# A change to a kernel

A Trainium2 kernel in Tile for eight cores. Each change is traced through the code before it is run; then its result is given, and at the end why.

## The inputs

From the reference program:

~~~python
D_MODEL = 1024
BATCH = 1
SEQ = 1024
DEPTH = 2
N_MIXERS = 2
N_A_LAYERS = (DEPTH + 1) // 2
N_B_LAYERS = DEPTH // 2
RMS_EPS = 1e-6
LRU_WIDTH = D_MODEL
LRU_HEADS = 4
LRU_BLOCK = LRU_WIDTH // LRU_HEADS
CONV_WIDTH = 4
LRU_C = 8.0
RWKV_HEAD = 64
RWKV_HEADS = D_MODEL // RWKV_HEAD
DECAY_LORA = 64
AAA_LORA = 64
GATE_LORA = 128
RWKV_GN_EPS = 64e-5
MEM_LEN = 256
MEM_HEADS = 4
MEM_HEAD_DIM = D_MODEL // MEM_HEADS
D_FF = 4 * D_MODEL
kernel_name = "hybrid_rglru_rwkv7_memxattn"
~~~

The reference program's inputs, by name, type and shape, before any split over the cores:

~~~text
x: bfloat16 [1, 1024, 1024]
mem: bfloat16 [1, 256, 1024]
ln_gains: bfloat16 [2, 6, 1024]
mem_norm: bfloat16 [1024]
a_conv_w: bfloat16 [1, 4, 1024]
a_conv_b: bfloat16 [1, 1024]
a_w_in: bfloat16 [1, 1024, 2048]
a_b_in: bfloat16 [1, 2048]
a_gate_w: bfloat16 [1, 2, 4, 256, 256]
a_gate_b: bfloat16 [1, 2, 4, 256]
a_lambda: bfloat16 [1, 1024]
a_w_out: bfloat16 [1, 1024, 1024]
a_b_out: bfloat16 [1, 1024]
b_mu: bfloat16 [1, 6, 1024]
b_w_rkv: bfloat16 [1, 3, 1024, 1024]
b_w0: bfloat16 [1, 1024]
b_w1: bfloat16 [1, 1024, 64]
b_w2: bfloat16 [1, 64, 1024]
b_a0: bfloat16 [1, 1024]
b_a1: bfloat16 [1, 1024, 64]
b_a2: bfloat16 [1, 64, 1024]
b_g1: bfloat16 [1, 1024, 128]
b_g2: bfloat16 [1, 128, 1024]
b_k_k: bfloat16 [1, 1024]
b_k_a: bfloat16 [1, 1024]
b_r_k: bfloat16 [1, 16, 64]
b_gn_g: bfloat16 [1, 1024]
b_gn_b: bfloat16 [1, 1024]
b_w_o: bfloat16 [1, 1024, 1024]
c_w_q: bfloat16 [2, 1024, 1024]
c_w_kv: bfloat16 [2, 1024, 2048]
c_w_o: bfloat16 [2, 1024, 1024]
m_w_up: bfloat16 [2, 1024, 4096]
m_w_down: bfloat16 [2, 4096, 1024]
~~~

## The kernel

This version passes the check below. Parts that the changes do not touch are left out, as marked.

~~~python
import math
from contextlib import ExitStack
import ml_dtypes
import numpy as np
import concourse.bass as bass
from concourse import mybir
from concourse.libnrt import PhysicalAddress, get_dma_mask_from_physical
from concourse.replica_groups import logical_to_physical_core_id
BF = mybir.dt.bfloat16
F = mybir.dt.float32
ALU = mybir.AluOpType
ACT = mybir.ActivationFunctionType
AX = mybir.AxisListType
GROUPS = [list(range(8))]
EPS = 1e-6
DECAY_C = math.exp(-0.5)
STOP = None
R_LN, R_MEMN, R_CW, R_CB, R_BIN, R_GB, R_LAM, R_BOUT, R_MU = 0, 12, 13, 17, 18, 20, 22, 23, 24
R_KK, R_KA, R_RK, R_GNG, R_GNB = 30, 31, 32, 33, 34
NROW = 35
NA = 24
def input_shard_spec():
    hd = ("core_a", "core_b")
    return {
        "mem": (None, "hbm", None),
        "c_w_q": (None, None, hd),
        "c_w_o": (None, hd, None),
    }
def _consts():
    i = np.arange(128)
    s, t = i[:, None], i[None, :]
    ident = (s == t).astype(np.float32)
# ... lines 33 to 36 left out
    for l in range(7):
        b = 1 << l
        lev.append(((s // (2 * b) == t // (2 * b)) & ((s // b) % 2 == 0) & ((t // b) % 2 == 1)).astype(np.float32) * sgn)
    tri = incl - (s <= 63).astype(np.float32)
    edge = np.zeros((128, 8), np.float32)
# ... lines 42 to 44 left out
    sel16[np.arange(1024) // 64, np.arange(1024)] = 1.0
    return np.concatenate([ident, bd, m4] + lev[1:] + [lev[0], tri, edge, sel16], 1).astype(ml_dtypes.bfloat16)
def kernel(tc, ins, outs):
    nc = tc.nc
    out = outs[0]
    V, S, P, T = nc.vector, nc.scalar, nc.gpsimd, nc.tensor
    pid = nc.partition_id()
    cst_np = _consts()
    cst_d = nc.inline_tensor(cst_np, name="kconsts")
    def bc3(ap, n):
        return ap.unsqueeze(2).broadcast_to([ap.shape[0], ap.shape[1], n])
    def coll(o, i, **kw):
        with tc.collective(replica_groups=GROUPS, shared_outs=[o], sems=1) as cc:
            (r,) = cc.sems
            inc = cc.remote_dma_broadcast_einops(o, i, remote_sem=r, **kw)
            cc.wait_inc(r, inc, acquire=[o])
    NRING = 12
# ... lines 62 to 69 left out
    ):
        l0es = inner.enter_context(ExitStack())
        l0p = l0es.enter_context(tc.sbuf_pool(name="l0", bufs=1))
        EP = {}
        def bank(name, dt=F, w=512):
            return ps.tile([128, w], dt, tag="b1", bufs=8, name=name)
        def pair(name):
            return [bank(name + "0"), bank(name + "1")]
        def K(ins):
            tc.keep_in_program_order(ins)
            return ins
        gb = {}
        specs = []
        def stat(w, c0, nch):
            v = w.rearrange("(k p) n -> p k n", p=128)
            for c in range(nch):
                specs.append(("s", v, c0 + c * 256))
        def mov(w, nch):
            v = w.rearrange("(c k p) n -> c p k n", p=128, k=2)
            for c in range(nch):
                specs.append(("m", v[c], 0))
        hcol = (pid // 2) * 256
        def pre_w(l):
            kvv = ins["c_w_kv"][l].rearrange("(k p) n -> p k n", p=128)
            specs.append(("d", kvv, 0))
            specs.append(("d", kvv, 1024))
            stat(ins["c_w_q"][l], 0, 1)
            mov(ins["c_w_o"][l], 1)
        names = {}
        def mark(n):
            names[n] = len(specs)
        mark("u"); stat(ins["a_w_in"][0], 1024, 4)
        mark("gate")
        for g in range(2):
            specs.append(("s", ins["a_gate_w"][0, g].rearrange("h (i p) j -> p (h i) j", p=128), 0))
        mark("y"); stat(ins["a_w_in"][0], 0, 4)
        mark("pre0"); pre_w(0)
        specs.append(("gain", "a1", ins["ln_gains"][0, 1, :]))
        mark("wout"); mov(ins["a_w_out"][0], 4)
        specs.append(("gain", "a3", ins["ln_gains"][0, 3, :]))
        specs.append(("gain", "a5", ins["ln_gains"][0, 5, :]))
        mark("up0"); stat(ins["m_w_up"][0], 0, 16)
        mark("dn0"); mov(ins["m_w_down"][0], 16)
        mark("lora"); specs.append(("lora", None, 0))
        mark("l2"); specs.append(("l2", None, 0))
        specs.append(("gain", "gnb", ins["b_gn_b"][0, :]))
        specs.append(("gain", "gng", ins["b_gn_g"][0, :]))
        specs.append(("gain", "b1", ins["ln_gains"][1, 1, :]))
        mark("k"); stat(ins["b_w_rkv"][0, 1], 0, 4)
        mark("r"); stat(ins["b_w_rkv"][0, 0], 0, 4)
        specs.insert(len(specs) - 3, ("hold", "x1", 0))
        mark("v"); mov(ins["b_w_rkv"][0, 2], 4)
        mark("g2"); specs.append(("g2", None, 0))
        mark("pre1"); pre_w(1)
        mark("wo"); mov(ins["b_w_o"][0], 4)
        specs.append(("gain", "b3", ins["ln_gains"][1, 3, :]))
        specs.append(("gain", "b5", ins["ln_gains"][1, 5, :]))
        mark("up1"); stat(ins["m_w_up"][1], 0, 16)
        mark("dn1"); mov(ins["m_w_down"][1], 16)
# ... lines 129 to 133 left out
        HOLD = {}
        def may_load(i):
            n = len(loaded)
            if n >= len(specs):
                return False
            if specs[n][0] == "hold":
                return specs[n][1] in HOLD
            if n in extra:
                return extra[n] in EP
            live = sum(1 for m in range(i, n) if m not in extra and loaded[m] is not None)
            return live < NRING - 1
        def load_next():
            i = len(loaded)
            kind, v, c0 = specs[i]
            if kind == "hold":
                src = HOLD[v]
                tk = cp.tile([1, 8], BF, name="ticket")
                K(nc.sync.dma_start(tk[:], src))
                loaded.append(None)
                return
            if kind == "gain":
                g = (l0p if v[0] == "a" else cp).tile([128, 1024], BF, name=f"gb_{v}")
                nc.sync.dma_start(g[:], c0.unsqueeze(0).broadcast_to([128, 1024]))
                gb[v] = g
                loaded.append(None)
                return
            if i in extra:
                t = EP[extra[i]].tile([128, 2048], BF, name=f"w{i}")
            else:
                t = ring.tile([128, 2048], BF, tag="ring", name=f"w{i}")
# ... lines 164 to 183 left out
            elif kind == "g2":
                nc.sync.dma_start(t[:, 0:1024], ins["b_g2"][0])
            loaded.append(t)
        def W(name, c=0):
            i = names[name] + c + (1 if name == "r" and c > 0 else 0)
            while may_load(i):
                load_next()
            return loaded[i]
        def Ws(name, c=0):
            return W(name, c)[:].rearrange("p (k n) -> p k n", k=8)
        def Wm(name, c=0):
            return W(name, c)[:].rearrange("p (k n) -> p k n", k=2)
        x0 = l0p.tile([128, 1024], BF, name="x0")
        nc.sync.dma_start(x0[:], ins["x"][0, bass.ds(pid * 128, 128), :])
        xh = l0p.tile([128, 1024], BF, name="xh")
        nc.sync.dma_start(xh[0:3, :], ins["x"][0, bass.ds((pid * 128 + 1021) % 1024, 3), :])
        cst = cp.tile([128, cst_np.shape[1]], BF, name="cst")
        identt = cp.tile([128, 128], BF, name="identt")
        nc.sync.dma_start(identt[:], cst_d[:, 0:128])
        ident = identt[:]
        bdm = cst[:, 128:256]
# ... lines 205 to 210 left out
        prm = cp.tile([128, 1024], BF, name="prm")
        prb = cp.tile([128, 1024], BF, name="prb")
        V.memset(prm[:], 0.0)
        def prow(eng, r, src):
            t, r = (prm, r) if r < NA else (prb, r - NA)
            eng.dma_start(t[r : r + src.shape[0], :], src)
        A, SY = nc.scalar, nc.sync
# ... lines 218 to 225 left out
        mem_t = l0p.tile([128, 1024], BF, name="mem_t")
# ... lines 227 to 237 left out
        def mkcols(t, n, nm):
            pcp = bank("pcp", BF, 1024)
            for j in range(8):
                T.transpose(pcp[:, j * 128 : (j + 1) * 128], t[:, j * 128 : (j + 1) * 128], ident)
            c = cp.tile([128, 8, n], F, name=nm)
            V.tensor_copy(out=c[:], in_=pcp[:].rearrange("p (j r) -> p j r", j=8)[:, :, 0:n])
            colt[nm] = c
        mkcols(prm, NA, "colsA")
        def loc(r):
            return (colt["colsA"], r) if r < NA else (colt["colsB"], r - NA)
        def col(r):
            t, r = loc(r)
            return t[:, :, r]
        def c1(r, j):
            t, r = loc(r)
            return t[:, j, r : r + 1]
        def oneh(r, n):
            r = r if r < NA else r - NA
            return ident[:, r : r + 1].broadcast_to([128, n])
        mhalf = cp.tile([128, 1], F, name="mhalf")
        V.memset(mhalf[:], -0.5)
        msk8 = cp.tile([128, 8], F, name="msk8")
        V.memset(msk8[:], 1.0)
        V.memset(msk8[:, 0:1], 0.0)
        msk = cp.tile([128, 1], F, name="msk")
        V.tensor_copy(out=msk[:], in_=msk8[:, bass.ds(pid, 1)])
        def small(name, w=1):
            return ap_.tile([128, w], F, name=name)
        def sumsq(src, out_ap):
            junk = ap_.tile([128, 1024], BF, name="junk", bufs=1)
            S.activation(out=junk[0 : src.shape[0], 0 : src.shape[1]], in_=src, func=ACT.Square, scale=1.0 / 32, accum_out=out_ap)
            return junk
        def warm(dst, n, dep=None):
            w = ident if dep is None else dep
            for _ in range(n):
                K(T.matmul(dst[:], lhsT=w, rhs=prm[:, 0:512], start=True, stop=True, skip_group_check=True))
        def rstd1(ss_ap, name, np_=128):
            v = small("v_" + name)
            V.tensor_scalar(out=v[0:np_, :], in0=ss_ap, scalar1=EPS, scalar2=None, op0=ALU.add)
            r = small("r_" + name)
            P.tensor_tensor(out=r[0:np_, :], in0=v[0:np_, :], in1=mhalf[0:np_, :], op=ALU.pow)
            return r, v
        def transpose_g(xb, grow, dst):
            for h in range(2):
                pt = bank("ptr", BF, 512)
                for jj in range(4):
                    j = 4 * h + jj
                    T.transpose(pt[:, jj * 128 : (jj + 1) * 128], xb[:, j * 128 : (j + 1) * 128], ident)
                p3 = pt[:].rearrange("p (j t) -> p j t", j=4)
                if h == 0:
                    V.tensor_tensor(out=dst[:, 0:4, :], in0=p3, in1=bc3(col(grow)[:, 0:4], 128), op=ALU.mult)
                else:
                    for jj in range(4):
                        S.activation(out=dst[:, 4 + jj, :], in_=p3[:, jj, :], func=ACT.Copy, scale=c1(grow, 4 + jj))
        def post(tps, gname, x_in, name, eps=None, nwarm=7):
            tg = ap_.tile([128, 1024], F, name="tg", bufs=1)
            ss = small("ss_" + name, 2)
            sl = [slice(0, 512), slice(512, 1024)]
            sumsq(tps[0][:], ss[:, 0:1])
            V.tensor_tensor(out=tg[:, sl[0]], in0=tps[0][:], in1=gb[gname][:, sl[0]], op=ALU.mult)
            junk = sumsq(tps[1][:], ss[:, 1:2])
            v = small("v_" + name)
            V.tensor_scalar(out=v[:], in0=ss[:, 0:1], scalar1=ss[:, 1:2], scalar2=EPS if eps is None else eps[:], op0=ALU.add, op1=ALU.add)
            r = small("r_" + name)
            P.tensor_tensor(out=r[:], in0=v[:], in1=mhalf[:], op=ALU.pow)
            V.tensor_tensor(out=tg[:, sl[1]], in0=tps[1][:], in1=gb[gname][:, sl[1]], op=ALU.mult)
            if nwarm:
                wb = bank("wb")
                warm(wb, nwarm, junk[:, 0:128])
            xb = rp.tile([128, 1024], BF, name="xb")
            for h in range(2):
                sl = slice(h * 512, (h + 1) * 512)
                V.scalar_tensor_tensor(out=xb[:, sl], in0=tg[:, sl], scalar=r[:], in1=x_in[:, sl], op0=ALU.mult, op1=ALU.add)
            def full():
                xn = rp.tile([128, 1024], F, name="xn")
                K(V.scalar_tensor_tensor(out=xn[:], in0=tg[:], scalar=r[:], in1=x_in[:], op0=ALU.mult, op1=ALU.add))
                return xn
            return xb, full
        def prenorm(x, grow, dst, name, nwarm=0):
            ss = small("ss_" + name, 2)
            for h in range(2):
                sl = slice(h * 512, (h + 1) * 512)
                junk = sumsq(x[:, sl], ss[:, h : h + 1])
            v = small("v_" + name)
            V.tensor_scalar(out=v[:], in0=ss[:, 0:1], scalar1=ss[:, 1:2], scalar2=EPS, op0=ALU.add, op1=ALU.add)
            if nwarm:
                warm(bank("wb"), nwarm, junk[:, 0:128])
            r = small("r_" + name)
            P.tensor_tensor(out=r[:], in0=v[:], in1=mhalf[:], op=ALU.pow)
            xs = ap_.tile([128, 1024], BF, name="xs", bufs=1)
            for h in range(2):
                sl = slice(h * 512, (h + 1) * 512)
                V.tensor_scalar(out=xs[:, sl], in0=x[:, sl], scalar1=r[:], scalar2=None, op0=ALU.mult)
            transpose_g(xs, grow, dst)
        def proj_tok(lhs, wname, nk, p, bias_row=None, tail=2):
            nch = nk // 2
            for c in range(nch - tail):
                w = Wm(wname, c)
                for kk in range(2):
                    k = 2 * c + kk
                    for hh in range(2):
                        T.matmul(p[hh][:], lhsT=lhs[:, k, :], rhs=w[:, kk, hh * 512 : (hh + 1) * 512], start=(k == 0), stop=False)
            for hh in range(2):
                for c in range(nch - tail, nch):
                    w = Wm(wname, c)
                    for kk in range(2):
                        k = 2 * c + kk
                        T.matmul(p[hh][:], lhsT=lhs[:, k, :], rhs=w[:, kk, hh * 512 : (hh + 1) * 512],
                                 start=(k == 0), stop=(k == nk - 1 and bias_row is None))
                if bias_row is not None:
                    T.matmul(p[hh][:], lhsT=bias_row[:], rhs=prm[:, hh * 512 : (hh + 1) * 512], start=False, stop=True)
        def proj_ch(rhs, wname, p, chunks=range(4)):
            for c in chunks:
                w = Ws(wname, c)
                for jj in range(2):
                    j = 2 * c + jj
                    o = (j % 4) * 128
                    for k in range(8):
                        T.matmul(p[j // 4][:, o : o + 128], lhsT=w[:, k, jj * 128 : (jj + 1) * 128], rhs=rhs[:, k, :], start=(k == 0), stop=(k == 7))
        def q4(b_):
            return b_[:].rearrange("p (a b) -> p a b", a=4)
        def dump(t):
            nc.sync.dma_start(out[0, 0:128, :], t)
        memT = cp.tile([128, 8, 128], BF, name="memT")
        def attn_pre(l):
            n = f"pre{l}"
            wk, wv, wq, wo = Ws(n, 0), Ws(n, 1), Ws(n, 2), Wm(n, 3)
            pkv = bank("pkv")
            for i, w in enumerate((wk, wv)):
# ... lines 367 to 369 left out
            kv = ap_.tile([128, 4, 128], BF, name="kv", bufs=1)
            S.copy(out=kv[:], in_=pkv[:].rearrange("p (a b) -> p a b", a=4))
            wqT = ap_.tile([128, 2, 1024], BF, name="wqT", bufs=1)
            for d in range(2):
                pq = bank("pq", BF, 1024)
                for k in range(8):
                    T.transpose(pq[:, k * 128 : (k + 1) * 128], wq[:, k, d * 128 : (d + 1) * 128], ident)
                S.copy(out=wqT[:, d, :], in_=pq[:])
            mv = ap_.tile([128, 2048], BF, name="mv", bufs=1)
            for hh in range(2):
                pm = bank("pm")
                for kk in range(4):
                    k = hh * 4 + kk
                    for d in range(2):
                        T.matmul(pm[:, kk * 128 : (kk + 1) * 128], lhsT=wqT[:, d, k * 128 : (k + 1) * 128], rhs=kv[:, d, :], start=(d == 0), stop=(d == 1))
                S.copy(out=mv[:, hh * 512 : (hh + 1) * 512], in_=pm[:])
            for h in range(2):
                pv = bank("pv")
                for d in range(2):
                    T.matmul(pv[:], lhsT=kv[:, 2 + d, :], rhs=wo[:, d, h * 512 : (h + 1) * 512], start=(d == 0), stop=(d == 1))
                S.copy(out=mv[:, 1024 + h * 512 : 1024 + (h + 1) * 512], in_=pv[:])
            return mv
        def attn_ag(mv, agp):
            agm = agp.tile([128, 8, 1024], BF, name="agm")
            agv = agp.tile([128, 8, 1024], BF, name="agv")
            with tc.collective(replica_groups=GROUPS, shared_outs=[agm[:], agv[:]], sems=2) as cc:
                incs = []
                for half, o in ((0, agm), (1, agv)):
                    incs.append(cc.remote_dma_broadcast_einops(o[:], mv[:, half * 1024 : (half + 1) * 1024], remote_sem=cc.sems[half], repeat="R p f -> S p R f"))
                cc.wait_inc(cc.sems[0], incs[0], acquire=[agm[:]])
                cc.wait_inc(cc.sems[1], incs[1], acquire=[agv[:]])
            return agm, agv
        TP = [None]
        FIN = [None]
        def attention(xgT, xb, agm, agv, name, nwarm):
# ... lines 405 to 408 left out
            V.tensor_scalar(out=rsc[:], in0=r[:], scalar1=1.0 / 16, scalar2=None, op0=ALU.mult)
            sc = pair("sc")
            warm(sc[0], nwarm)
            pb = TP[0].tile([128, 4, 256], BF, name="pb", bufs=1)
            pT = TP[0].tile([128, 8, 128], BF, name="pT", bufs=1)
            c = pair("cps")
            for b in range(2):
                for k in range(8):
# ... lines 417 to 437 left out
        def mlp(xgT, xb, l, name):
# ... lines 439 to 444 left out
            h = TP[0].tile([128, 32, 128], BF, name="hmid", bufs=1)
            for b in range(8):
# ... lines 447 to 453 left out
                rl = TP[0].tile([128, 512], BF, name="rl", bufs=2)
# ... lines 455 to 459 left out
        def tail_block(xb, full, l, agm, agv):
            with tc.sbuf_pool(name=f"tail{l}", bufs=1, reuse_waits="tile") as tp_:
                TP[0] = tp_
                return tail_body(xb, full, l, agm, agv)
        def tail_body(xb, full, l, agm, agv):
            pfx = "ab"[l]
            xgT = TP[0].tile([128, 8, 128], BF, name="xgT", bufs=2)
# ... lines 467 to 473 left out
            xgT = TP[0].tile([128, 8, 128], BF, name="xgT", bufs=2)
# ... lines 475 to 482 left out
        with tc.sbuf_pool(name="lru", bufs=1, reuse_waits="tile") as lp:
            hnT = lp.tile([128, 8, 132], BF, name="hnT")
            prenorm(x0, 0, hnT[:, :, 3:131], "x0")
            ssh = small("ssh")
            junk = ap_.tile([128, 1024], BF, name="junk", bufs=1)
# ... lines 488 to 494 left out
            cv = lp.tile([128, 8, 128], BF, name="cv")
            dgs = {}
            u = lp.tile([128, 8, 132], BF, name="u")
            def conv(b):
                pc = bank("pc")
                for jj in range(4):
                    j = 4 * b + jj
                    for tp in range(4):
                        T.matmul(pc[:, jj * 128 : (jj + 1) * 128], lhsT=dgs[j // 2][:, j % 2, tp, :], rhs=u[:, j, tp : tp + 128], start=(tp == 0), stop=False)
                    T.matmul(pc[:, jj * 128 : (jj + 1) * 128], lhsT=prm[:, j * 128 : (j + 1) * 128], rhs=oneh(R_CB, 128), start=False, stop=True)
                V.tensor_copy(out=cv[:, 4 * b : 4 * b + 4, :], in_=pc[:].rearrange("p (a b) -> p a b", a=4))
            for c in range(4):
# ... lines 507 to 516 left out
                dg = dgs[c] = lp.tile([128, 2, 4, 128], BF, name="dg", tag="dg", bufs=3)
# ... lines 518 to 522 left out
            spc = lp.tile([128, 8], F, name="spc")
            K(S.activation(out=spc[:], in_=col(R_LAM), func=ACT.Softplus, scale=-1.0))
            V.tensor_scalar(out=spc[:], in0=spc[:], scalar1=-4.0, scalar2=None, op0=ALU.mult)
            la = lp.tile([128, 8, 128], F, name="la")
            ib = lp.tile([128, 8, 128], F, name="ib")
            a = lp.tile([128, 8, 128], F, name="a")
            az = lp.tile([128, 8, 128], F, name="az")
            hl = lp.tile([128, 8, 128], F, name="hl")
            Ac = lp.tile([128, 8, 128], F, name="Ac")
            P.memset(az[:], 0.0)
            pay = lp.tile([128, 2, 8], F, name="pay")
            wr, wi = Ws("gate", 0), Ws("gate", 1)
            def gate(w, g, b):
                pg = bank("pgt")
                for jj in range(4):
                    j = 4 * b + jj
                    h, jt = j // 2, j % 2
                    o = jj * 128
                    for it in range(2):
                        T.matmul(pg[:, o : o + 128], lhsT=w[:, 2 * h + it, jt * 128 : (jt + 1) * 128], rhs=cv[:, 2 * h + it, :], start=(it == 0), stop=False)
                    T.matmul(pg[:, o : o + 128], lhsT=prm[:, j * 128 : (j + 1) * 128], rhs=oneh(R_GB + g, 128), start=False, stop=True)
                return pg[:].rearrange("p (a b) -> p a b", a=4)
# ... lines 545 to 567 left out
            y = lp.tile([128, 8, 128], BF, name="y")
# ... lines 569 to 579 left out
            rc = lp.tile([128, 8, 16], F, name="rc")
# ... lines 581 to 586 left out
            D0 = lp.tile([128, 8, 9], F, name="D0")
            D1 = lp.tile([128, 8, 9], F, name="D1")
# ... lines 589 to 592 left out
            SC = lp.tile([128, 8, 9], F, name="SC")
            fl = lambda t: t[:].rearrange("p a b -> p (a b)")
            V.tensor_tensor_scan(out=fl(SC), data0=fl(D0), data1=fl(D1), initial=0.0, op0=ALU.mult, op1=ALU.add)
            car = lp.tile([128, 8], F, name="car")
            V.tensor_copy(out=car[:].unsqueeze(2), in_=SC[:, :, bass.ds(pid, 1)])
            hy = lp.tile([128, 8, 128], BF, name="hy")
            for j in range(8):
                V.scalar_tensor_tensor(out=hy[:, j, :], in0=Ac[:, j, :], scalar=car[:, j : j + 1], in1=hl[:, j, :], op0=ALU.mult, op1=ALU.add)
            selbo = lp.tile([128, 128], BF, name="selbo")
# ... lines 602 to 621 left out
        with tc.sbuf_pool(name="rwP", bufs=1, reuse_waits="tile") as pp_:
            PERS = ("AR", "Bc", "Kc", "vc", "bvt", "gt", "Wr", "Bt", "Kt", "dgm", "dg2")
            cur = [None]
            def bt(name, shape=(128, 8, 128), dt=BF):
                return (pp_ if name in PERS else cur[0]).tile(list(shape), dt, name=name)
            with tc.sbuf_pool(name="rwA", bufs=1, reuse_waits="tile") as lp:
# ... lines 628 to 751 left out
                AR = bt("AR", (128, 8, 2, 128))
# ... lines 753 to 798 left out
            with tc.sbuf_pool(name="rwB", bufs=1, reuse_waits="tile") as lp:
                cur[0] = lp
                TT = bt("TT", (128, 16, 512))
# ... lines 802 to 816 left out
                with tc.sbuf_pool(name="rwI", bufs=1, reuse_waits="tile") as ip:
                    ident4 = ident.unsqueeze(1).broadcast_to([128, 4, 128])
                    Ta, Tb, Pc, Nc = {}, {}, {}, {}
                    for g in range(4):
                        g4 = slice(4 * g, 4 * g + 4)
                        Ta[g] = ip.tile([128, 4, 3, 128], BF, name="Ta", tag="Ta", bufs=4)
                        Tb[g] = ip.tile([128, 4, 3, 128], BF, name="Tb", tag="Tb", bufs=4)
                        pq = Pi[:, g4, :]
                        V.tensor_tensor(out=pq, in0=TT[:, g4, 0:128], in1=lm0.unsqueeze(1).broadcast_to([128, 4, 128]), op=ALU.mult)
                        pn = bank("pn")
                        T.matmul(pn[:], lhsT=ident, rhs=ident4, start=True, stop=False, skip_group_check=True)
                        for i in range(4):
                            T.matmul(pn[:, i * 128 : (i + 1) * 128], lhsT=Pi[:, 4 * g + i, :], rhs=ident, start=False, stop=True, skip_group_check=True)
                        Nc[g] = ip.tile([128, 512], BF, name="N", tag="N", bufs=4)
                        S.copy(out=Nc[g][:], in_=pn[:])
                        Pc[g] = pq.rearrange("p a b -> p (a b)")
                        V.tensor_tensor(out=pq, in0=pq, in1=ident4, op=ALU.add)
                        for i in range(4):
                            V.tensor_tensor(out=Ta[g][:, i], in0=TT[:, 4 * g + i, 0:128].unsqueeze(1).broadcast_to([128, 3, 128]), in1=lmask[:, 0:3, :], op=ALU.mult)
                    for g in range(4):
                        for i in range(4):
                            P.tensor_tensor(out=Tb[g][:, i], in0=TT[:, 4 * g + i, 0:128].unsqueeze(1).broadcast_to([128, 3, 128]), in1=lmask[:, 3:6, :], op=ALU.mult)
                    for lev in range(6):
                        w_ = 2 << lev
                        def half(ap, e):
                            return ap.rearrange("p (m two b) -> p m two b", two=2, b=w_)[:, :, e, :]
                        def packed(ap):
                            return ap.rearrange("p (m b) -> p m b", b=w_)
                        Z = {}
                        for g in range(4):
                            pz = bank("pzz")
                            for i in range(4):
                                T.matmul(pz[:, i * 128 : (i + 1) * 128], lhsT=(Ta if lev < 3 else Tb)[g][:, i, lev % 3, :], rhs=Nc[g][:, i * 128 : (i + 1) * 128], start=True, stop=True)
                            Z[g] = ip.tile([128, 512], BF, name="Z", tag="Z", bufs=5)
                            S.copy(out=Z[g][:], in_=pz[:])
                        for g in range(4):
                            pc, nn = Pc[g], Nc[g][:]
                            hd = [slice(i * 128, (i + 1) * 128) for i in range(4)]
                            if lev < 5:
                                pn = bank("pn")
                                for i in range(4):
                                    T.matmul(packed(pn[:, i * 64 : (i + 1) * 64]), lhsT=pc[:, hd[i]], rhs=half(Z[g][:, hd[i]], 0), start=True, stop=True)
                                V.tensor_tensor(out=half(nn, 0), in0=packed(pn[:, 0:256]), in1=half(nn, 0), op=ALU.add)
                            pp = bank("pp")
                            add_pe = g % 2 == 0
                            if add_pe:
                                T.matmul(packed(pp[:, 0:256]), lhsT=ident, rhs=half(pc, 1), start=True, stop=False, skip_group_check=True)
                            for i in range(4):
                                T.matmul(packed(pp[:, i * 64 : (i + 1) * 64]), lhsT=Z[g][:, hd[i]], rhs=half(pc[:, hd[i]], 1), start=not add_pe, stop=True, skip_group_check=add_pe)
                            if add_pe:
                                S.copy(out=half(pc, 1), in_=packed(pp[:, 0:256]))
                            else:
                                V.tensor_tensor(out=half(pc, 1), in0=packed(pp[:, 0:256]), in1=half(pc, 1), op=ALU.add)
                        if lev == 1:
                            for h in range(16):
                                if raw[h]:
                                    V.tensor_tensor(out=TT[:, h, 128:512], in0=TT[:, h, 128:512], in1=m4[:, 128:512], op=ALU.mult)
                        if lev == 2:
                            for src, dgs, dst, sgn in ((AR[:, :, 0, :], dgm, None, -1.0), (Bc[:], dg2, Bt, 1.0), (Kc[:], dg2, Kt, 1.0)):
                                for b in range(2):
                                    pt = bank("ptt")
                                    for jj in range(4):
                                        j = 4 * b + jj
                                        T.matmul(pt[:, jj * 128 : (jj + 1) * 128], lhsT=src[:, j, :], rhs=dgs[:, j, :], start=True, stop=True)
                                    if dst is None:
                                        V.tensor_scalar(out=Wr[:, 8 * b : 8 * b + 8, 0:64], in0=pt[:].rearrange("p (h n) -> p h n", h=8), scalar1=-1.0, scalar2=None, op0=ALU.mult)
                                    else:
                                        S.copy(out=dst[:, b * 512 : (b + 1) * 512], in_=pt[:])
                            for b in range(2):
                                pw = bank("pw")
                                for i in range(8):
                                    h = 8 * b + i
                                    T.matmul(pw[:, i * 64 : (i + 1) * 64], lhsT=TT[:, h, 256:384], rhs=vc[:, h * 64 : (h + 1) * 64], start=True, stop=True)
                                V.tensor_copy(out=Wr[:, 8 * b : 8 * b + 8, 64:128], in_=pw[:].rearrange("p (a b) -> p a b", a=8))
                ag1es = inner.enter_context(ExitStack())
                agp = ag1es.enter_context(tc.sbuf_pool(name="ag1", bufs=1, side="right", reuse_waits="tile"))
                with tc.sbuf_pool(name="rwC", bufs=1, reuse_waits="tile") as lp:
                    cur[0] = lp
                    yg = bt("yg", (128, 16, 64))
                    ysq = bt("ysq", (128, 16, 64))
                    var = bt("var", (128, 16), F)
                    epsg = bt("epsg", (128, 1), F)
                    V.memset(epsg[:], 64e-5)
                    z = yg
                    zg = bt("zg")
                    QT = bt("QT")
                    UAz = bt("UAz", (128, 8, 2, 128))
                    P.memset(UAz[:], 0.0)
                    U0 = bt("U0", (128, 8, 2, 64))
                    for b in range(4):
                        pu = bank("puu")
                        for i in range(4):
                            h = 4 * b + i
                            T.matmul(pu[:, i * 128 : (i + 1) * 128], lhsT=Pi[:, h, :], rhs=Wr[:, h, :], start=True, stop=True)
                        p5 = pu[:].rearrange("p (j e c n) -> p j e c n", j=2, e=2, c=2)
                        for e in range(2):
                            V.tensor_copy(out=UAz[:, 2 * b : 2 * b + 2, e, e * 64 : e * 64 + 64], in_=p5[:, :, e, 0, :])
                        S.copy(out=U0[:, 2 * b : 2 * b + 2, :, :], in_=p5[:, :, :, 1, :])
                    pay = bt("pay1", (128, 8, 256))
                    bd3 = bdm.unsqueeze(1).broadcast_to([128, 4, 128])
                    for b in range(2):
                        pg = bank("pgg")
                        ph = bank("phh")
                        for i in range(4):
                            j = 4 * b + i
                            sl = slice(i * 128, (i + 1) * 128)
                            js = slice(j * 128, (j + 1) * 128)
                            for e in range(2):
                                T.matmul(pg[:, sl], lhsT=UAz[:, j, e, :], rhs=Bt[:, js], start=(e == 0), stop=False)
                            T.matmul(pg[:, sl], lhsT=dgm[:, j, :], rhs=dg2[:, j, :], start=False, stop=True)
                            T.matmul(ph[:, sl], lhsT=Bt[:, js], rhs=U0[:, j].rearrange("p e n -> p (e n)"), start=True, stop=False)
                            T.matmul(ph[:, sl], lhsT=Kt[:, js], rhs=vc[:, js], start=False, stop=True)
                        V.tensor_tensor(out=pay[:, 4 * b : 4 * b + 4, 0:128], in0=pg[:].rearrange("p (a b) -> p a b", a=4), in1=bd3, op=ALU.mult)
                        V.tensor_tensor(out=pay[:, 4 * b : 4 * b + 4, 128:256], in0=ph[:].rearrange("p (a b) -> p a b", a=4), in1=bd3, op=ALU.mult)
                    rec = bt("rec", (128, 8, 256))
                    coll(rec[:], pay[:], rearrange="R p S f -> S p R f")
                    XS = bt("XS")
                    V.memset(XS[:, 0, :], 0.0)
                    for r in range(7):
                        px = bank("px")
                        T.matmul(px[:, 0:128], lhsT=ident, rhs=rec[:, r, 128:256], start=True, stop=False)
                        T.matmul(px[:, 0:128], lhsT=rec[:, r, 0:128], rhs=XS[:, r, :], start=False, stop=True)
                        V.tensor_copy(out=XS[:, r + 1, :], in_=px[:, 0:128])
                    X0 = bt("X0")
                    coll(X0[:], XS[:], rearrange="R p S f -> S p R f")
                    W("wo", 3)
                    agm, agv = attn_ag(mv1, agp)
                    yps = pair("yps")
                    for h in range(16):
                        j, e = h // 2, h % 2
                        hs = slice(h * 64, (h + 1) * 64)
                        hq = slice(h % 8 * 64, h % 8 * 64 + 64)
                        T.matmul(yps[h // 8][:, hq], lhsT=TT[:, h, 128:256], rhs=U0[:, j, e, :], start=(h % 8 == 0), stop=False, skip_group_check=True)
                        T.matmul(yps[h // 8][:, hq], lhsT=TT[:, h, 384:512], rhs=vc[:, hs], start=False, stop=False, skip_group_check=True)
                    for b in range(2):
                        pq = bank("pqq")
                        for i in range(4):
                            j = 4 * b + i
                            sl = slice(i * 128, (i + 1) * 128)
                            for e in range(2):
                                T.matmul(pq[:, sl], lhsT=UAz[:, j, e, :], rhs=TT[:, 2 * j + e, 128:256], start=(e == 0), stop=False)
                            T.matmul(pq[:, sl], lhsT=dgm[:, j, :], rhs=AR[:, j, 1, :], start=False, stop=True)
                        S.copy(out=QT[:, 4 * b : 4 * b + 4, :], in_=pq[:].rearrange("p (a b) -> p a b", a=4))
                    for j in range(8):
                        T.matmul(yps[j // 4][:, (j % 4) * 128 : (j % 4 + 1) * 128], lhsT=QT[:, j, :], rhs=X0[:, j, :], start=False, stop=True, skip_group_check=True)
                    K(S.activation(out=epsg[:], in_=epsg[:], func=ACT.Sqrt))
                    K(V.memset(epsg[:], 64e-5))
                    h8 = lambda t: t[:].rearrange("p (h n) -> p h n", h=8)
                    for b in range(2):
                        hs = slice(8 * b, 8 * b + 8)
                        S.activation(out=ysq[:, hs, :], in_=h8(yps[b]), func=ACT.Square)
                        V.tensor_tensor(out=yg[:, hs, :], in0=h8(yps[b]), in1=gb["gng"][:].rearrange("p (h n) -> p h n", h=16)[:, hs, :], op=ALU.mult)
                        V.tensor_reduce(out=var[:, hs], in_=ysq[:, hs, :], axis=AX.X, op=ALU.add)
                        S.activation(out=var[:, hs], in_=var[:, hs], func=ACT.Sqrt, scale=1.0 / 64, bias=epsg[:])
                        V.reciprocal(out=var[:, hs], in_=var[:, hs])
                    for b in range(2):
                        hs = slice(8 * b, 8 * b + 8)
                        V.tensor_tensor(out=z[:, hs, :], in0=yg[:, hs, :], in1=bc3(var[:, hs], 64), op=ALU.mult)
                        V.tensor_tensor(out=z[:, hs, :], in0=z[:, hs, :], in1=bvt[:, hs, :], op=ALU.add)
                        ptz = bank("ptz", BF, 512)
                        for jj in range(4):
                            j = 4 * b + jj
                            T.transpose(ptz[:, jj * 128 : (jj + 1) * 128], z[:, 2 * j : 2 * j + 2, :].rearrange("p h n -> p (h n)"), ident)
                        V.tensor_tensor(out=zg[:, 4 * b : 4 * b + 4, :], in0=ptz[:].rearrange("p (a b) -> p a b", a=4), in1=gt[:, 4 * b : 4 * b + 4, :], op=ALU.mult)
                    tps = pair("tps")
                    proj_tok(zg, "wo", 8, tps, tail=2)
                    xb, full = post(tps, "b1", x, "p1")
                    if STOP == "rwkv":
                        dump(xb[:])
                        return
        with tc.sbuf_pool(name="finp", bufs=1, reuse_waits="tile") as fp:
            FIN[0] = fin = fp.tile([128, 7, 1024], BF, name="fin")
            with tc.sbuf_pool(name="e1", bufs=1, reuse_waits="tile") as e1p:
                EP["e1"] = e1p
                xb, full = tail_block(xb, full, 1, agm, agv)
                if STOP == "att1":
                    return
            with tc.collective(replica_groups=GROUPS, shared_outs=[fin[:]], sems=2) as cc:
                for arm in tc.SwitchCoreId([mybir.EngineType.Pool]):
                    rank = arm.logical % 8
                    node = arm.node_id_4
                    def route(q):
                        phys = logical_to_physical_core_id(arm.logical - rank + q, node)
                        return phys, logical_to_physical_core_id(arm.logical - rank, node)
                    for h in range(2):
                        sl = slice(h * 512, (h + 1) * 512)
                        if rank:
                            me, dst = route(rank)
                            pa = PhysicalAddress.from_phys(dst)
                            cc.remote_dma(fin[:, rank - 1, sl], xb[:, sl], remote_sem=cc.sems[h], pid=pa.pnc, routing_id=arm.pa.rid,
                                          dma_engine_mask=get_dma_mask_from_physical(me, dst))
                        else:
                            if h == 0:
                                cc.wait_entry_barrier(synchronizes=[fin[:]])
                            n = sum(get_dma_mask_from_physical(*route(q)).bit_count() for q in range(1, 8))
                            cc.wait_inc(cc.sems[h], n, acquire=[fin[:, :, sl]])
            for h in range(2):
                sl = slice(h * 512, (h + 1) * 512)
                nc.scalar.dma_start(out[0, 0:128, sl], xb[:, sl])
                nc.sync.dma_start(out[0, 128:1024, sl].rearrange("(r p) d -> p r d", p=128), fin[:, :, sl])
~~~

## The check

Each version is built for the chip and then run in the instruction-level simulator with its race detector on. The run must end, and the outputs must be finite and agree with the reference within bounds. A version can fail by a data race, a semaphore race, a deadlock, NaN or inf, wrong values, a read of memory that it has not written, or a refusal by the build. The simulator fills memory that was never written with NaN and refuses most reads of bytes that still belong to an earlier tile. Tile gives a tile its slot at its first write; tiles of one tag take their slots in the order in which the code first writes them, while other ready work may be reordered; a deadlock over slots is found when the kernel is built.

## Change 1, to the kernel above

~~~diff
--- before.py
+++ after.py
@@ -113,7 +113,6 @@
         mark("lora"); specs.append(("lora", None, 0))
         mark("l2"); specs.append(("l2", None, 0))
         specs.append(("gain", "gnb", ins["b_gn_b"][0, :]))
-        specs.append(("gain", "gng", ins["b_gn_g"][0, :]))
         specs.append(("gain", "b1", ins["ln_gains"][1, 1, :]))
         mark("k"); stat(ins["b_w_rkv"][0, 1], 0, 4)
         mark("r"); stat(ins["b_w_rkv"][0, 0], 0, 4)
@@ -329,21 +328,21 @@
                 sl = slice(h * 512, (h + 1) * 512)
                 V.tensor_scalar(out=xs[:, sl], in0=x[:, sl], scalar1=r[:], scalar2=None, op0=ALU.mult)
             transpose_g(xs, grow, dst)
-        def proj_tok(lhs, wname, nk, p, bias_row=None, tail=2):
+        def proj_tok(lhs, wname, nk, p, bias_row=None, tail=2, go=True):
             nch = nk // 2
             for c in range(nch - tail):
                 w = Wm(wname, c)
                 for kk in range(2):
                     k = 2 * c + kk
                     for hh in range(2):
-                        T.matmul(p[hh][:], lhsT=lhs[:, k, :], rhs=w[:, kk, hh * 512 : (hh + 1) * 512], start=(k == 0), stop=False)
+                        T.matmul(p[hh][:], lhsT=lhs[:, k, :], rhs=w[:, kk, hh * 512 : (hh + 1) * 512], start=go and k == 0, stop=False, skip_group_check=not go)
             for hh in range(2):
                 for c in range(nch - tail, nch):
                     w = Wm(wname, c)
                     for kk in range(2):
                         k = 2 * c + kk
                         T.matmul(p[hh][:], lhsT=lhs[:, k, :], rhs=w[:, kk, hh * 512 : (hh + 1) * 512],
-                                 start=(k == 0), stop=(k == nk - 1 and bias_row is None))
+                                 start=go and k == 0, stop=(k == nk - 1 and bias_row is None), skip_group_check=not go)
                 if bias_row is not None:
                     T.matmul(p[hh][:], lhsT=bias_row[:], rhs=prm[:, hh * 512 : (hh + 1) * 512], start=False, stop=True)
         def proj_ch(rhs, wname, p, chunks=range(4)):
@@ -892,12 +891,20 @@
                 agp = ag1es.enter_context(tc.sbuf_pool(name="ag1", bufs=1, side="right", reuse_waits="tile"))
                 with tc.sbuf_pool(name="rwC", bufs=1, reuse_waits="tile") as lp:
                     cur[0] = lp
-                    yg = bt("yg", (128, 16, 64))
                     ysq = bt("ysq", (128, 16, 64))
                     var = bt("var", (128, 16), F)
                     epsg = bt("epsg", (128, 1), F)
                     V.memset(epsg[:], 64e-5)
-                    z = yg
+                    z = bt("z", (128, 16, 64))
+                    gt2 = bt("gt2")
+                    P.tensor_tensor(out=gt2[:], in0=gt[:], in1=bc3(col(R_GNG), 128), op=ALU.mult)
+                    bvg = bt("bvg")
+                    for b in range(2):
+                        ptb = bank("ptb", BF, 512)
+                        for jj in range(4):
+                            j = 4 * b + jj
+                            T.transpose(ptb[:, jj * 128 : (jj + 1) * 128], bvt[:, 2 * j : 2 * j + 2, :].rearrange("p h n -> p (h n)"), ident)
+                        V.tensor_tensor(out=bvg[:, 4 * b : 4 * b + 4, :], in0=q4(ptb), in1=gt[:, 4 * b : 4 * b + 4, :], op=ALU.mult)
                     zg = bt("zg")
                     QT = bt("QT")
                     UAz = bt("UAz", (128, 8, 2, 128))
@@ -912,8 +919,7 @@
                         for e in range(2):
                             V.tensor_copy(out=UAz[:, 2 * b : 2 * b + 2, e, e * 64 : e * 64 + 64], in_=p5[:, :, e, 0, :])
                         S.copy(out=U0[:, 2 * b : 2 * b + 2, :, :], in_=p5[:, :, :, 1, :])
-                    pay = bt("pay1", (128, 8, 256))
-                    bd3 = bdm.unsqueeze(1).broadcast_to([128, 4, 128])
+                    pay = bt("pay1")
                     for b in range(2):
                         pg = bank("pgg")
                         ph = bank("phh")
@@ -926,20 +932,32 @@
                             T.matmul(pg[:, sl], lhsT=dgm[:, j, :], rhs=dg2[:, j, :], start=False, stop=True)
                             T.matmul(ph[:, sl], lhsT=Bt[:, js], rhs=U0[:, j].rearrange("p e n -> p (e n)"), start=True, stop=False)
                             T.matmul(ph[:, sl], lhsT=Kt[:, js], rhs=vc[:, js], start=False, stop=True)
-                        V.tensor_tensor(out=pay[:, 4 * b : 4 * b + 4, 0:128], in0=pg[:].rearrange("p (a b) -> p a b", a=4), in1=bd3, op=ALU.mult)
-                        V.tensor_tensor(out=pay[:, 4 * b : 4 * b + 4, 128:256], in0=ph[:].rearrange("p (a b) -> p a b", a=4), in1=bd3, op=ALU.mult)
-                    rec = bt("rec", (128, 8, 256))
+                        for e in range(2):
+                            rs = slice(e * 64, e * 64 + 64)
+                            V.tensor_copy(out=pay[rs, 4 * b : 4 * b + 4, 0:64], in_=q4(pg)[rs, :, rs])
+                            S.copy(out=pay[rs, 4 * b : 4 * b + 4, 64:128], in_=q4(ph)[rs, :, rs])
+                    rec = bt("rec")
                     coll(rec[:], pay[:], rearrange="R p S f -> S p R f")
-                    XS = bt("XS")
+                    pxs = pair("px")
+                    tps = pair("tps")
+                    for c in range(4):
+                        w = Wm("wo", c)
+                        for kk in range(2):
+                            k = 2 * c + kk
+                            for hh in range(2):
+                                T.matmul(tps[hh][:], lhsT=bvg[:, k, :], rhs=w[:, kk, hh * 512 : (hh + 1) * 512], start=(k == 0), stop=False, skip_group_check=True)
+                    XS = bt("XS", (128, 8, 64))
                     V.memset(XS[:, 0, :], 0.0)
-                    for r in range(7):
-                        px = bank("px")
-                        T.matmul(px[:, 0:128], lhsT=ident, rhs=rec[:, r, 128:256], start=True, stop=False)
-                        T.matmul(px[:, 0:128], lhsT=rec[:, r, 0:128], rhs=XS[:, r, :], start=False, stop=True)
-                        V.tensor_copy(out=XS[:, r + 1, :], in_=px[:, 0:128])
-                    X0 = bt("X0")
+                    V.tensor_copy(out=XS[:, 1, :], in_=rec[:, 0, 64:128])
+                    for r in range(1, 7):
+                        px = pxs[r // 4][:, r % 4 * 128 : r % 4 * 128 + 64]
+                        T.matmul(px, lhsT=ident, rhs=rec[:, r, 64:128], start=True, stop=False, skip_group_check=True)
+                        for e in range(2):
+                            rs = slice(e * 64, e * 64 + 64)
+                            T.matmul(px[rs, :], lhsT=rec[rs, r, 0:64], rhs=rec[rs, 0, 64:128] if r == 1 else XS[rs, r, :], start=False, stop=True, skip_group_check=True)
+                        V.tensor_copy(out=XS[:, r + 1, :], in_=px)
+                    X0 = bt("X0", (128, 8, 64))
                     coll(X0[:], XS[:], rearrange="R p S f -> S p R f")
-                    W("wo", 3)
                     agm, agv = attn_ag(mv1, agp)
                     yps = pair("yps")
                     for h in range(16):
@@ -957,29 +975,27 @@
                                 T.matmul(pq[:, sl], lhsT=UAz[:, j, e, :], rhs=TT[:, 2 * j + e, 128:256], start=(e == 0), stop=False)
                             T.matmul(pq[:, sl], lhsT=dgm[:, j, :], rhs=AR[:, j, 1, :], start=False, stop=True)
                         S.copy(out=QT[:, 4 * b : 4 * b + 4, :], in_=pq[:].rearrange("p (a b) -> p a b", a=4))
-                    for j in range(8):
-                        T.matmul(yps[j // 4][:, (j % 4) * 128 : (j % 4 + 1) * 128], lhsT=QT[:, j, :], rhs=X0[:, j, :], start=False, stop=True, skip_group_check=True)
+                    for h in range(16):
+                        j, rs = h // 2, slice(h % 2 * 64, h % 2 * 64 + 64)
+                        T.matmul(yps[h // 8][:, h % 8 * 64 : h % 8 * 64 + 64], lhsT=QT[rs, j, :], rhs=X0[rs, j, :], start=False, stop=True, skip_group_check=True)
                     K(S.activation(out=epsg[:], in_=epsg[:], func=ACT.Sqrt))
                     K(V.memset(epsg[:], 64e-5))
                     h8 = lambda t: t[:].rearrange("p (h n) -> p h n", h=8)
                     for b in range(2):
                         hs = slice(8 * b, 8 * b + 8)
                         S.activation(out=ysq[:, hs, :], in_=h8(yps[b]), func=ACT.Square)
-                        V.tensor_tensor(out=yg[:, hs, :], in0=h8(yps[b]), in1=gb["gng"][:].rearrange("p (h n) -> p h n", h=16)[:, hs, :], op=ALU.mult)
                         V.tensor_reduce(out=var[:, hs], in_=ysq[:, hs, :], axis=AX.X, op=ALU.add)
                         S.activation(out=var[:, hs], in_=var[:, hs], func=ACT.Sqrt, scale=1.0 / 64, bias=epsg[:])
                         V.reciprocal(out=var[:, hs], in_=var[:, hs])
                     for b in range(2):
                         hs = slice(8 * b, 8 * b + 8)
-                        V.tensor_tensor(out=z[:, hs, :], in0=yg[:, hs, :], in1=bc3(var[:, hs], 64), op=ALU.mult)
-                        V.tensor_tensor(out=z[:, hs, :], in0=z[:, hs, :], in1=bvt[:, hs, :], op=ALU.add)
+                        V.tensor_tensor(out=z[:, hs, :], in0=h8(yps[b]), in1=bc3(var[:, hs], 64), op=ALU.mult)
                         ptz = bank("ptz", BF, 512)
                         for jj in range(4):
                             j = 4 * b + jj
                             T.transpose(ptz[:, jj * 128 : (jj + 1) * 128], z[:, 2 * j : 2 * j + 2, :].rearrange("p h n -> p (h n)"), ident)
-                        V.tensor_tensor(out=zg[:, 4 * b : 4 * b + 4, :], in0=ptz[:].rearrange("p (a b) -> p a b", a=4), in1=gt[:, 4 * b : 4 * b + 4, :], op=ALU.mult)
-                    tps = pair("tps")
-                    proj_tok(zg, "wo", 8, tps, tail=2)
+                        V.tensor_tensor(out=zg[:, 4 * b : 4 * b + 4, :], in0=ptz[:].rearrange("p (a b) -> p a b", a=4), in1=gt2[:, 4 * b : 4 * b + 4, :], op=ALU.mult)
+                    proj_tok(zg, "wo", 8, tps, tail=2, go=False)
                     xb, full = post(tps, "b1", x, "p1")
                     if STOP == "rwkv":
                         dump(xb[:])
~~~

### Trace

1. The hunks, in order.
 - Specs: the `gng` gain entry goes, and with it one `cp` tile of 2 KiB.
 - `proj_tok`: gains `go=True`, which alters `start` and `skip_group_check`.
 - Head of rwC: `yg` goes and `z` is its own tile. New `gt2` and `bvg` appear, with two `ptb` banks of tag `b1`.
 - `pay1`: shrinks from (128, 8, 256) to (128, 8, 128), filled by half-partition copies. `bd3` goes.
 - `rec`: shrinks likewise. `pxs` is a pair of banks, and `tps` is filled early from `bvg`.
 - `XS` and `X0`: become (128, 8, 64). The recurrence uses 64-row matmuls. `W("wo", 3)` goes.
 - `yps`: the last term becomes 16 matmuls on 64 rows each.
 - Normalisation: `gng` and `bvt` leave the token side; `gt2` replaces `gt`. The last `proj_tok` has `go=False`.

2. Does removing a spec shift an index? Every `names[...]` is `len(specs)` at its mark. The hold is inserted at `len(specs) - 3`, straight after the four `r` chunks, so it still lands between r0 and r1, and `W` adds 1 for `r` with c > 0. The `extra` table is built in lines left out. The printed use of `gb["gng"]` is removed too.

3. Is `proj_tok` unchanged for other callers? With `go=True`, `start=go and k == 0` equals k == 0, and `skip_group_check` is False. With `go=False`, no matmul starts a group.

4. Algebra of the new normalisation. Before: zg = (y·gng·var + bvt)ᵀ·gt. After: zg = (y·var)ᵀ·gt·gng, and `bvg` = bvtᵀ·gt goes through `wo` separately. The sum is the same. `col(R_GNG)` gives [128, 8] and `bc3` makes it [128, 8, 128], the shape of `gt`. R_GNG = 33 is at least NA = 24, so it is row 9 of `prb`, read through `colsB`. The load of that row and the making of `colsB` are in lines left out, and so is the dtype of `bvt`. Neither can be charged as a fault. The GpSimd multiply has only SBUF operands, and each `ptb` multiply has one PSUM input.

5. Early fill of `tps`. For k = 0, hh = 0 and hh = 1 each start their own bank over all 512 columns. For k = 1 through 7, `start` is False. The recurrence then works in px banks and the heads in `yps` banks, so no `start=True` touches a `tps` bank. `proj_tok(..., go=False)` adds k = 0..7 and stops at k = 7. Columns and partitions are all covered, so the written-bits are set for every added element. This closes.

6. Can slots of `b1` run out? `tps` takes 2 of 8 from here to `post`. The px pair takes 2 and ends with its copies. Then `yps` takes 2, `pqq` up to 2, `ptz` up to 2 and `wb` 1 once earlier ones are released. First writes run ptb, puu, pgg/phh, tps, px, yps, pqq, ptz, and each waits only on work written earlier. No cycle appears.

7. Does the weight ring starve? `wo` chunks 0 to 3 are now read twice. At c = 3, loads may be written up to index wo+13, and wo+0 and wo+1 are both still to be read by `proj_tok`. Before the change `W("wo", 3)` was also called before `proj_tok`, giving the same loads and the same pending readers. The reads of wo+0 and wo+1 need only tiles already loaded, so later loads wait for them without holding them up. Unready loads need not be placed ahead of ready work. This closes on the printed lines.

8. `pay` and the collectives. The old mask kept the two diagonal 64×64 blocks. The new copies take `q4(pg)[rs, :, rs]` for e = 0 (0:64) and e = 1 (64:128), which are the same values packed into 64 columns. All 128 partitions, 8 pairs and 128 columns of `pay` are written before `coll`. The exchange gives `rec[:, r, :]` from rank r.

9. The recurrence by hand.
 - XS[0] = 0 and XS[1] = rec[:, 0, 64:128].
 - r = 1: px is bank 0, columns 128:192. The identity matmul writes H₁, then e = 0 and e = 1 add G₁ᵀX₁, with X₁ taken from `rec`.
 - r = 4: bank 1, columns 0:64.
 - r = 6: bank 1, columns 256:320, giving XS[7].
 A later start in the same bank clears bits of a finished group and not its data. The vector read of one column range and the next matmul into the same bank belong to one tile, so Tile orders them. Values are right.

10. In the same loop, the e = 0 matmul reads partitions 0..63 and writes output partitions 0..63, while e = 1 reads 64..127 and writes 64..127. Those are different row tiles in one bank, on different quadrants. The Trainium skill's page "PSUM — Partial Sum Buffer" quotes the vendor that different row tiles may not access one bank at the same time, while its measured collision is per bank × quadrant. This pair is therefore suspect but not settled.

11. The `yps` term. For h = 0, `rs` = 0:64, so `lhsT=QT[0:64, 0, :]` has 64 rows and 128 columns and the output is yps[0] on all 128 partitions, columns 0:64. For h = 1, `rs` = 64:128, with output in the same bank, columns 64:128, again on all 128 partitions. The middle pair h = 8, 9 does this in yps[1], and the last pair h = 14, 15 as well. Every neighbouring pair is two row tiles writing the same bank × all four quadrants, 64 fp32 columns each.

12. Does anything order h = 0 against h = 1? Both are TensorE instructions into one tile, with no engine change between them, so queue order is all they have. "TensorE: Matmul & The Clock Gate" says that matmuls on differing row groups run concurrently, starting about 4 ns apart. The PSUM page says that two TensorE writes from different row tiles of one tiling mode into one bank × quadrant raise the collision from 4 fp32 columns up. Tile's dependency tracking serialises pairs of two engines in a bank but leaves two TensorE row tiles to queue order. The removed code used `QT[:, j, :]` with all 128 rows, a single row tile, so it had no such pair. This suspicion stays open and is a finding.

13. Are the yps values otherwise right? The block-diagonal product splits exactly into the two heads: QT rows e·64.. times X0[rs, j] of 64 columns lands at h % 8 · 64. Bits are set by the earlier h loop, whose only start is at h % 8 == 0.

14. Remaining places. SBUF: yg (2 KiB) goes and z returns it, gt2 and bvg add 4 KiB, pay and rec drop 2 KiB each, XS and X0 drop 1 KiB each, and the `gng` tile drops 2 KiB. The total shrinks. `epsg`, `ysq` and `var` keep their order. z reads `yps` with `var` from SBUF, so there is one PSUM input.

15. Weighing. The arithmetic, slots and space hold as far as printed. The fault met on every schedule is the run of 64-row matmuls alternating between row tiles 0 and 64 into the same `yps` bank, preceded by the milder px pair. That is a PSUM bank conflict with nothing ordering the two writes. The forecast is a failure of that class. The doubt is whether the simulator's detector separates row tiles of TensorE.

Verdict before the run: it fails with a data race (chance of passing: 42 in 100).

### Result

The version failed with a data race.

~~~text
concourse.bass_interp.WorkerRaceCondition: Worker process crashed during simulation: 2 (exit code 1), 3 (exit code 1), 4 (exit code 1), 5 (exit code 1), 7 (exit code 1), 8 (exit code 1)
Worker 2 raised bass_rust.PsumBankConflict: PSUM bank conflict (core 1): PE WRITE(yps0_2960) and the earlier PE WRITE(yps0_2960) both use PSUM bank 5, partitions 0-31, and nothing orders them: the earlier instruction is PE instruction #3292 and engine PE is only synchronized with PE instructions through #3266. PSUM collision: two Tensor Engine matmuls from different row tiles (stationary operands at SBUF partitions 0 and 64, tiling mode 64x128) write the same PSUM bank quadrant (partitions 0-127 and 0-127) without ordering. The PE array runs different row tiles of one tiling mode concurrently; [cut]
Prior Instruction I-3022 :  PE Matmult wait:S[DMAHOSTGEN2_88]>=48 out=[dt.float32@yps0_2960_set:[[512, 128], [1, 64]]] in=[dt.bfloat16@X0_2947_set:[[512, 64], [1, 64]], dt.bfloat16@QT_2800_set:[[1024, 64], [1, 128]]] start_tensor_calc=False stop_tensor_calc=True tile_size=(64, 128) tile_position=(0, 0) ldweights=False  layer=timed_kernel
Current Instruction I-3023 :  PE Matmult out=[dt.float32@yps0_2960_set+64:[[512, 128], [1, 64]]] in=[dt.bfloat16@X0_2947_set+32768:[[512, 64], [1, 64]], dt.bfloat16@QT_2800_set+65536:[[1024, 64], [1, 128]]] start_tensor_calc=False stop_tensor_calc=True tile_size=(64, 128) tile_position=(64, 0) ldweights=False  layer=timed_kernel
Prior Instruction Traceback:
File "kernel.py", line 980, in kernel
T.matmul(yps[h // 8][:, h % 8 * 64 : h % 8 * 64 + 64], lhsT=QT[rs, j, :], rhs=X0[rs, j, :], start=False, stop=True, skip_group_check=True)
~~~

## Trying a fix

Steps 11 and 12 found this: I-3022 and I-3023 are h = 0 and h = 1, row tiles 0 and 64, both writing `yps0_2960` in bank 5 across partitions 0-127. A repair needs one row tile: 128-row `QT` against zero-padded, block-diagonal `X0`, keeping the 64-column exchange.

~~~diff
--- before.py
+++ after.py
@@ -949,4 +949,6 @@
                     XS = bt("XS", (128, 8, 64))
                     V.memset(XS[:, 0, :], 0.0)
+                    X0z = bt("X0z")
+                    V.memset(X0z[:], 0.0)
                     V.tensor_copy(out=XS[:, 1, :], in_=rec[:, 0, 64:128])
                     for r in range(1, 7):
@@ -976,7 +978,9 @@
                             T.matmul(pq[:, sl], lhsT=dgm[:, j, :], rhs=AR[:, j, 1, :], start=False, stop=True)
                         S.copy(out=QT[:, 4 * b : 4 * b + 4, :], in_=pq[:].rearrange("p (a b) -> p a b", a=4))
-                    for h in range(16):
-                        j, rs = h // 2, slice(h % 2 * 64, h % 2 * 64 + 64)
-                        T.matmul(yps[h // 8][:, h % 8 * 64 : h % 8 * 64 + 64], lhsT=QT[rs, j, :], rhs=X0[rs, j, :], start=False, stop=True, skip_group_check=True)
+                    for e in range(2):
+                        rs = slice(e * 64, e * 64 + 64)
+                        V.tensor_copy(out=X0z[rs, :, rs], in_=X0[rs, :, :])
+                    for j in range(8):
+                        T.matmul(yps[j // 4][:, (j % 4) * 128 : (j % 4 + 1) * 128], lhsT=QT[:, j, :], rhs=X0z[:, j, :], start=False, stop=True, skip_group_check=True)
                     K(S.activation(out=epsg[:], in_=epsg[:], func=ACT.Sqrt))
                     K(V.memset(epsg[:], 64e-5))
~~~

All writes into `yps` now use 128 stationary rows. The zero blocks remove cross-head terms. `X0z` costs 2 KiB, which brings rwC back to its size before the change, while `gng` stays saved in `cp`. The px halves write different quadrants, and this core passed them before X0 arrived, so they stay. Remaining risks are the new Vector wait for `X0` and wrong values from `colsB`, whose loading is left out; both look smaller than the likelihood of a pass. Chance of passing: 84 in 100.

The patched version passed the check.

The run confirms that the patch cures the fault; the patched version was not run on a chip. `X0z` serves as a zero-padded copy. It adds the order that its data need: two Vector copies wait for `X0`, and the `yps` matmuls wait for the copies. It gives up the sixteen 64-row matmuls and 2 KiB, but keeps the 64-column exchange. "A repair needs one row tile" is too strong: a bank per row tile would also do. `colsB` rests on left-out lines. The px pair is unchanged, on different quadrants.

## Why change 1 failed

The deciding rule is on the Trainium skill's PSUM page: TensorE writes from different row tiles of one tiling mode may not meet unordered in one bank × quadrant. Queue order does not separate them, and disjoint columns do not help.

The kernel before the change was protected by `lhsT=QT[:, j, :]`, one full 128-row tile.

A chip would be harmed: the page measures error 1004 from 4 fp32 columns per matmul, and these write 64.

The trace in hindsight. The forecast was right; steps 11 and 12 decided it.

Step 7's "up to index wo+13" rests on the `extra` table. Two gain entries follow the four `wo` chunks and are not counted as live, so ten more ring tiles reach wo+15 if no entry on the way is in `extra`. The `extra` table is left out; an entry in it is not counted either, and one whose pool is not yet in `EP` stops the loads earlier.

Step 11 is false in "Every neighbouring pair": h = 7 and h = 8 write different banks, so 14 of the 15 neighbouring pairs share one.

Step 10's doubt about the px pair is settled for the simulator only, since the patched version keeps those lines and passes. The message settles step 15's doubt about the detector. Step 4 rested on left-out lines.

To carry over. When a full-height matmul is split into half-partition ones, compare the start partition of the operands of neighbouring TensorE matmuls. Two row tiles of one tiling mode that write one bank × quadrant with no wait or explicit drain between them can collide, even in disjoint columns and in queue order.
